# A change to a kernel

A Trainium2 kernel in Tile. Each change is traced through the code before it is run; then its result is given, and at the end why.

## The inputs

From the reference program:

~~~python
D_MODEL = 2048
BATCH = 1
SEQ = 256
DEPTH = 2
CHUNK = 64
N_A_LAYERS = DEPTH // 2
N_B_LAYERS = DEPTH - N_A_LAYERS
RWKV_HEAD = 64
RWKV_HEADS = D_MODEL // RWKV_HEAD
DECAY_LORA = 96
AAA_LORA = 96
MV_LORA = 64
GATE_LORA = 256
N_MIX = 6
LNX_EPS = 1e-5 * RWKV_HEAD
FOX_HEAD = 128
FOX_HEADS = D_MODEL // FOX_HEAD
Q_BLOCK = 128
D_FF = 4 * D_MODEL
RMS_EPS = 1e-6
kernel_name = "rwkv7_fox_yoco_hybrid"
_drawn_inputs = setup_inputs
def setup_inputs(seed: int = 0) -> dict:
    key = jax.random.key(seed)
    ks = iter(jax.random.split(key, 40))
    D = D_MODEL
    nrm = lambda shape, scale: jax.random.normal(next(ks), shape, jnp.float32) * scale
    unif = lambda shape, lo, hi: jax.random.uniform(next(ks), shape, jnp.float32, lo, hi)
    na, nb = N_A_LAYERS, N_B_LAYERS
    return {
        "x": nrm((BATCH, SEQ, D), 1.0),
        "mix_norm": 1.0 + nrm((DEPTH, D), 0.02),
        "ffn_norm": 1.0 + nrm((DEPTH, D), 0.02),
        "final_norm": 1.0 + nrm((D,), 0.02),
        "rwkv_x_mix": unif((na, N_MIX, D), 0.0, 1.0),
        "rwkv_w_rkv": nrm((na, 3, D, D), D ** -0.5),
        "rwkv_w0": unif((na, D), -6.0, -1.0),
        "rwkv_w1": nrm((na, D, DECAY_LORA), D ** -0.5),
        "rwkv_w2": nrm((na, DECAY_LORA, D), 0.5 * DECAY_LORA ** -0.5),
        "rwkv_a0": nrm((na, D), 0.1),
        "rwkv_a1": nrm((na, D, AAA_LORA), D ** -0.5),
        "rwkv_a2": nrm((na, AAA_LORA, D), AAA_LORA ** -0.5),
        "rwkv_v0": nrm((na - 1, D), 0.1),
        "rwkv_v1": nrm((na - 1, D, MV_LORA), D ** -0.5),
        "rwkv_v2": nrm((na - 1, MV_LORA, D), MV_LORA ** -0.5),
        "rwkv_g1": nrm((na, D, GATE_LORA), D ** -0.5),
        "rwkv_g2": nrm((na, GATE_LORA, D), GATE_LORA ** -0.5),
        "rwkv_k_k": 0.85 + nrm((na, D), 0.02),
        "rwkv_k_a": 1.0 + nrm((na, D), 0.02),
        "rwkv_r_k": nrm((na, RWKV_HEADS, RWKV_HEAD), 0.1),
        "rwkv_lnx_w": 1.0 + nrm((na, D), 0.02),
        "rwkv_lnx_b": nrm((na, D), 0.02),
        "rwkv_w_o": nrm((na, D, D), D ** -0.5),
        "kv_norm": 1.0 + nrm((D,), 0.02),
        "w_kvf": nrm((D, 2 * D + FOX_HEADS), D ** -0.5),
        "b_f": nrm((FOX_HEADS,), 0.1),
        "fox_w_q": nrm((nb, D, D), D ** -0.5),
        "fox_w_o": nrm((nb, D, D), D ** -0.5),
        "mlp_w_up": nrm((DEPTH, D, D_FF), D ** -0.5),
        "mlp_w_down": nrm((DEPTH, D_FF, D), D_FF ** -0.5),
    }
def setup_inputs(seed=0):
    import zlib
    import numpy as np
    out = dict(_drawn_inputs(seed))
    spreads = {}
    factors = {'final_norm': 25.468,
     'rwkv_w1': 4.344,
     'rwkv_w2': 4.286,
     'rwkv_k_k': 17.761,
     'rwkv_k_a': 4.313,
     'rwkv_lnx_w': 5.174,
     'rwkv_lnx_b': 4.873,
     'kv_norm': 16.942,
     'b_f': 2.721,
     'ffn_norm': 2.735}
    for name, (base, spread) in spreads.items():
        noise = np.random.default_rng([zlib.crc32(name.encode()), seed]).standard_normal(out[name].shape)
        drawn = base * np.exp(spread * noise) if base else spread * noise
        out[name] = __import__('jax').numpy.asarray(drawn.astype(out[name].dtype))
    for name, factor in factors.items():
        out[name] = (out[name] * factor).astype(out[name].dtype)
    return out
~~~

## The kernel

This version passes the check below. Parts that the changes do not touch are left out, as marked.

~~~python
import math
from contextlib import ExitStack
import numpy as np
import concourse.bass as bass
import concourse.tile as tile
from concourse import mybir
from concourse._compat import with_exitstack
F32 = mybir.dt.float32
F32R = mybir.dt.float32r
F16 = mybir.dt.float16
AF = mybir.ActivationFunctionType
ALU = mybir.AluOpType
PSUM = bass.MemoryType.PSUM
DRAM = bass.MemoryType.DRAM
P = 128
T = 256
D = 2048
KT = D // P
FF = 4 * D
CH = 64
NCH = T // CH
NPAIR = D // P
HEADS = 16
LN_EPS = 1e-5 * 64
RMS_EPS = 1e-6
CDEC = math.exp(-0.5)
NEG = -1.0e30
WK, WRAW, WSP = 4, 3, 3
# ... lines 29 to 35 stand in the diff
    for k, n in d.items():
        r[k] = (o, n)
        o += n
    return r, o
C32_OFF, C32_N = _offsets(C32)
C16_OFF, C16_N = _offsets(C16)
def shape_constants():
    p = np.arange(P)
    q = p % CH
# ... lines 45 to 51 stand in the diff
    c["scan"] = np.tile((np.arange(T) % CH != 0)[None, :], (P, 1))
    c["causal"] = np.where(p[None, :] <= p[:, None], 0.0, NEG)
    a32 = np.concatenate([np.asarray(c[k], np.float32) for k in C32], axis=1)
    e = {}
    for s in range(6):
        b = 1 << s
        m = half & (q[:, None] // (2 * b) == q[None, :] // (2 * b)) & (q[:, None] // b % 2 == 1) \
            & (q[None, :] // b % 2 == 0)
        f = np.eye(P) - m
        e[f"ib{s}"] = np.concatenate([f[0:CH, 0:CH], f[CH:P, CH:P]], axis=0)
        if s == 0:
            e["ib0t"] = np.concatenate([f[0:CH, 0:CH].T, f[CH:P, CH:P].T], axis=0)
    e["ids"] = np.concatenate([np.eye(CH), np.eye(CH)], axis=0)
    a16 = np.concatenate([np.asarray(e[k], np.float16) for k in C16], axis=1)
# ... lines 66 to 74 stand in the diff
}
SHARE_A = {"h": 3, "l": 3}
SHARE_B = {"h": 8, "l": 5}
PLAN_A = {
    "mr": (3.117, 3.255), "gk2": (2.804, 3.767), "prep5": (4.812, 5.199), "gk3": (3.779, 4.774), "gk0": (0.018, 1.0),
    "lw": (1.301, 1.351), "prep1": (2.24, 2.752), "prep7": (5.997, 6.874), "prep3": (3.133, 3.994),
    "prep6": (5.44, 5.729), "la": (-0.073, 0.944), "mv": (5.546, 6.186), "mk": (-0.011, 0.967),
    "prep0": (1.549, 2.333), "prep4": (3.923, 4.327), "prep2": (2.968, 3.282), "lg": (3.551, 4.149),
    "h": (-0.438, 0.641), "gate": (5.522, 6.28), "gk1": (2.069, 2.581), "inv0": (5.268, 6.426), "gr0": (3.9, 4.8),
    "gr1": (4.8, 5.5), "gr2": (5.5, 6.222), "gr3": (6.294, 6.9),
# ... lines 85 to 93 left out
AFTER = {"gate": ["lg"], "mv": [f"gk{g}" for g in range(4)], "mr": [],
         "wo2": ["rec5"], "wo3": ["rec5"], "wo0": ["wo2", "wo3"], "wo1": ["wo2", "wo3"]}
AFTER.update({f"prep{u}": [f"gk{u // 2}", "lw", "la"] for u in range(8)})
# ... lines 97 to 99 left out
def trunk_kernel(ctx: ExitStack, tc: tile.TileContext, xin, vecs, bfv, c32, c16, w_rkv, w1, w2, a1, a2, g1, g2,
                 w_o, w_kvf, fox_q, fox_o, w_up, w_down, out):
    nc = tc.nc
    mm = nc.tensor.matmul
    act = nc.scalar.activation
    V = nc.vector
    G = nc.gpsimd
    dma = nc.sync.dma_start
    ldma = nc.sync.dma_start
    sdma = nc.sync.dma_start
    nc.scalar.preload_act_table_set("natural_log_exp_and_others")
    cpool = ctx.enter_context(tc.tile_pool(name="const", bufs=1))
    wraw = ctx.enter_context(tc.tile_pool(name="wraw", bufs=4))
    wsp = ctx.enter_context(tc.tile_pool(name="wsp", bufs=5))
    big = ctx.enter_context(tc.tile_pool(name="big", bufs=1))
    psm = ctx.enter_context(tc.tile_pool(name="psm", bufs=4, space=PSUM))
    pss = ctx.enter_context(tc.tile_pool(name="pss", bufs=4, space=PSUM))
    dpool = ctx.enter_context(tc.tile_pool(name="scratch", bufs=1, space=DRAM))
    opA = big.tile([P, KT, 2, T], F32R, name="opA")
    opB = big.tile([P, KT, 2, T], F32R, name="opB")
# ... lines 120 to 126 stand in the diff
    dma(vec, vecs)
    k32 = cpool.tile([P, C32_N], F32, name="k32")
    dma(k32, c32)
    k16 = cpool.tile([P, C16_N], F16, name="k16")
    dma(k16, c16)
    bf = cpool.tile([HEADS, 1], F32, name="bf")
    dma(bf, bfv)
    ones = cpool.tile([P, P], F32, name="ones")
    G.memset(ones, 1.0)
    eps_r = cpool.tile([P, 1], F32, name="eps_r")
    G.memset(eps_r, RMS_EPS)
    eps_l = cpool.tile([P, 1], F32, name="eps_l")
    G.memset(eps_l, LN_EPS)
    negv = cpool.tile([P, 2 * KT], F32, name="negv")
    def C(n):
        o, m = (C32_OFF[n] if n in C32_OFF else C16_OFF[n])
        return (k32 if n in C32_OFF else k16)[:, o:o + m]
    def vcol(n, k):
        i = VIX[n] * KT + k
        return vec[:, i:i + 1]
    V.tensor_scalar(negv[:, 0:KT], vec[:, VIX["w0"] * KT:VIX["w0"] * KT + KT], -1.0, None, op0=ALU.mult)
    V.tensor_scalar(negv[:, KT:2 * KT], vec[:, VIX["a0"] * KT:VIX["a0"] * KT + KT], -1.0, None, op0=ALU.mult)
    def cp(n, o, i):
        if ENG[n] == "S":
            nc.scalar.copy(o, i)
        else:
            (V if ENG[n] == "V" else G).tensor_copy(o, i)
    def tt(n, o, a, b, op):
        (V if ENG[n] == "V" else G).tensor_tensor(o, a, b, op=op)
    def side(name):
        return pss.tile([P, 512], F32, tag="side", name=name)
    def bcast(ap, n):
        return ap[:, None, :].to_broadcast([ap.shape[0], n, ap.shape[1]])
    share = {"n": 0, "h": 0, "l": 0}
    def load_split(src, p, nk, n, per=1, wraw=wraw, wsp=wsp):
# ... lines 162 to 164 left out
        for k in range(0, nk, per):
# ... lines 166 to 172 left out
            (G if share["l"] and c % share["l"] == 0 else V).tensor_tensor(
# ... lines 174 to 176 left out
    def mm3(ps, wh, wl, xh, xl, first, last, bank_first=True):
        mm(ps, wh, xh, start=first and bank_first, stop=False, skip_group_check=True)
        mm(ps, wh, xl, start=False, stop=False, skip_group_check=True)
        mm(ps, wl, xh, start=False, stop=last, skip_group_check=True)
    def gemm_steps(w, col, xh, xl, evac, ks=None, ps=None, ready=None):
        ks = list(range(KT)) if ks is None else list(ks)
        if ps is None:
            ps = []
        fresh = not ps
        if fresh:
            ps += [psm.tile([P, 2, T], F32, tag="mm", name="mm") for _ in range(2)]
        for k0 in ks[::2]:
            hl = load_split(w[k0 * P:(k0 + 2) * P, col:col + 512].rearrange("(k p) n -> p k n", p=P), P, 2, 512)
            for kk in range(2):
                k = k0 + kk
                assert ready is None or ready(k)
                h, lo = hl[kk]
                for m in range(4):
                    mm3(ps[m // 2][:, m % 2, :], h[:, m * P:(m + 1) * P], lo[:, m * P:(m + 1) * P],
                        xh[:, k, :], xl[:, k, :], k == ks[0] and fresh, k == KT - 1, m % 2 == 0)
                yield
        if evac is not None:
# ... lines 199 to 201 left out
    def gemm_wide(w, col, x, name, pool, wpools, evac):
        wide["n"] += 1
        ps = [(psm if wide["n"] % 2 else pss).tile([P, 512], F32, tag="mm" if wide["n"] % 2 else "side", name="mmw")
              for _ in range(4)]
        for k0 in range(0, KT, WK):
            hl = load_split(w[k0 * P:(k0 + WK) * P, col:col + 512].rearrange("(k p) n -> p k n", p=P), P, WK, 512, 2,
                            *wpools)
            for kk in range(WK):
                k = k0 + kk
                h, lo = hl[kk]
                for m in range(4):
                    mm(ps[m], h[:, m * P:(m + 1) * P], x[:, k].rearrange("p h t -> p (h t)"), start=k == 0, stop=False,
                       skip_group_check=True)
                    mm(ps[m][:, 0:T], lo[:, m * P:(m + 1) * P], x[:, k, 0, :], start=False, stop=k == KT - 1,
                       skip_group_check=True)
# ... lines 217 to 223 left out
        for _ in gemm_steps(*args, **kw):
            pass
    def play(plan, streams, finished):
        order = sorted((b + (e - b) * (j + 0.5) / (streams[n][1] + 1), i, n)
                       for i, (n, (b, e)) in enumerate(plan.items()) for j in range(streams[n][1] + 1))
        for _, _, n in order:
            if n not in finished:
                assert all(m in finished for m in AFTER.get(n, ())), n
                if next(streams[n][0], finished) is finished:
                    finished.add(n)
# ... lines 234 to 243 left out
    def chain(*gens):
        for g in gens:
            yield from g
    class Norm:
        def __init__(self, pool, name):
            self.pool, self.name = pool, name
            self.acc = pool.tile([P, 2, T], F32, tag="nacc", name="nacc")
            self.first, self.tail = True, []
        def add(self, kp, last=False):
            xs = xT[:, 2 * kp:2 * kp + 2, :]
            if last:
                self.tail.append(self.pool.tile([P, 2, T], F32, tag="nsq", name="nsq"))
                act(self.tail[-1], xs, AF.Square)
            elif self.first:
                act(self.acc, xs, AF.Square)
                self.first = False
            else:
                sq = self.pool.tile([P, 2, T], F32, tag="nsq", name="nsq")
                act(sq, xs, AF.Square)
                G.tensor_tensor(self.acc, self.acc, sq, op=ALU.add)
        def ln(self):
            ps = side("nps")[:, 0:T]
            parts = [self.acc[:, 0, :], self.acc[:, 1, :]]
            if self.tail:
                a, b = self.tail
                V.tensor_tensor(a, a, b, op=ALU.add)
                V.tensor_tensor(a[:, 0, :], a[:, 0, :], a[:, 1, :], op=ALU.add)
                parts.append(a[:, 0, :])
            for j, t in enumerate(parts):
                mm(ps, ones, t, start=j == 0, stop=j == len(parts) - 1)
            self.l = self.pool.tile([P, T], F32, tag="nln", name="nln")
            act(self.l, ps, AF.Ln, bias=eps_r, scale=1.0 / D)
        def power(self, e, tag, scale=None):
            r = self.pool.tile([P, T], F32, tag=tag, name=tag)
            act(r, self.l, AF.Exp, scale=e)
            if scale is not None:
                V.tensor_scalar(r, r, scale, None, op0=ALU.mult)
            return r
    def operand(gain, kp, oh, ol):
        for k in (2 * kp, 2 * kp + 1):
            act(oh[:, k, :], xT[:, k, :], AF.Copy, scale=vcol(gain, k))
            V.scalar_tensor_tensor(ol[:, k, :], xT[:, k, :], vcol(gain, k), oh[:, k, :].bitcast(F32),
                                   op0=ALU.mult, op1=ALU.subtract)
    def split(src, oh, ol, gp=False):
        nc.scalar.copy(oh, src)
        (G if gp else V).tensor_tensor(ol, src, oh.bitcast(F32), op=ALU.subtract)
    def mlp(layer, norm, pool, wpools, a, b, final):
        r2 = None
        for c in range(FF // D):
            for g in range(4):
                def up_evac(i, t, g=g):
                    act(t, t, AF.Relu)
                    s = pool.tile([P, 2, T], F32, tag="ms", name="ms", bufs=3)
                    G.tensor_tensor(s, t, t, op=ALU.mult)
                    k = 4 * g + 2 * i
                    split(s, b[:, k:k + 2, 0, :], b[:, k:k + 2, 1, :])
                gemm_wide(w_up[layer], c * D + g * 512, a, "mt", pool, wpools, up_evac)
                if r2 is None:
                    norm.ln()
                    r2 = norm.power(-1.0, "nr2")
            for g in range(4):
                def down_evac(i, t, g=g, c=c):
                    k = 4 * g + 2 * i
                    V.tensor_tensor(t, t, bcast(r2, 2), op=ALU.mult)
                    xs = xT[:, k:k + 2, :]
                    end = c == FF // D - 1
                    (V if end and g == 3 else G).tensor_tensor(xs, xs, t, op=ALU.add)
                    if end:
                        final(2 * g + i)
                gemm_wide(w_down[layer, c * D:(c + 1) * D, :], g * 512, b, "mt", pool, wpools, down_evac)
    HA, HB = slice(0, 64), slice(64, 128)
# ... lines 315 to 323 stand in the diff
    def c3(t):
        return t.rearrange("p (c t) -> p c t", c=NCH)
    def c8(t):
        if len(t.shape) == 3:
            return t.rearrange("p q (c t) -> p (q c) t", c=NCH)
        return t.rearrange("p q c t -> p (q c) t")
    evpool = ctx.enter_context(tc.tile_pool(name="evac", bufs=2))
    def evac_copy(t, b, ps):
        cp(f"ev{b}", t, ps)
    def spill_evac(dst, g):
        def ev(b, ps):
            t = evpool.tile([P, 2, T], F32, tag="ev", name="ev")
            evac_copy(t, b, ps)
            sdma(dst[2 * g + b], fl(t))
        return ev
    ipctx, ppctx = ExitStack(), ExitStack()
    ip = ipctx.enter_context(tc.tile_pool(name="inv", bufs=1, reuse_waits="tile"))
    pp = ppctx.enter_context(tc.tile_pool(name="proj", bufs=1, reuse_waits="tile"))
    hT = pp.tile([P, KT, T + 1], F32, name="hT")
    dT = xT
    G.memset(hT[:, :, 0:1], 0.0)
    gh = pp.tile([P, 2, T], F32, name="gh")
    rs = gh[:, 0, :]
# ... lines 347 to 356 stand in the diff
    def on(n):
        return lambda k: k % MIX[n][0] < MIX[n][1]
    def h_d(k):
        V.scalar_tensor_tensor(hT[:, k, 1:], xT[:, k, :], vcol("mix0", k), rs, op0=ALU.mult, op1=ALU.mult)
        (V if on("h")(k) else G).tensor_tensor(dT[:, k, :], hT[:, k, 0:T], hT[:, k, 1:], op=ALU.subtract)
    def h_steps():
        for k in range(KT):
            h_d(k)
            mixed["h"] = k + 1
            yield
    def mix(n, k, fast):
        assert k < mixed["h"]
        xs = pp.tile([P, T], F32, tag="xs", name="xs", bufs=3)
        if fast:
            V.scalar_tensor_tensor(xs, dT[:, k, :], vcol(f"xm{n}", k), hT[:, k, 1:], op0=ALU.mult, op1=ALU.add)
        else:
            act(xs, dT[:, k, :], AF.Copy, scale=vcol(f"xm{n}", k))
            G.tensor_tensor(xs, xs, hT[:, k, 1:], op=ALU.add)
        return xs
    def mix_steps(n, oh, ol, fast):
        for k in range(KT):
            split(mix(n, k, fast(k)), oh[:, k, :], ol[:, k, :], ENG["mixl"] == "G")
            mixed[n] = k + 1
            yield
    def lora_in(n, w, rank, nk, fast, done):
        nm = (rank + P - 1) // P
        ps = side("lps").rearrange("p (m t) -> p m t", m=2)
        for k0 in range(0, KT, nk):
            raw = wraw.tile([P, nk, rank], F32, tag="wr", name="wr")
            dma(raw, w[k0 * P:(k0 + nk) * P, :].rearrange("(k p) n -> p k n", p=P))
            for kk in range(nk):
                k = k0 + kk
                xs = mix(n, k, fast(k))
                for m in range(nm):
                    c0, c1 = m * P, min(rank, (m + 1) * P)
                    mm(ps[0:c1 - c0, m, :], raw[:, kk, c0:c1], xs, start=k == 0 and m == 0, stop=k == KT - 1,
                       skip_group_check=True)
                yield
        done(ps)
    def sigmoid_tail(o, e):
        act(e, e, AF.Ln, bias=ones[0:e.shape[0], 0:1])
        act(o, e, AF.Exp, scale=-1.0)
    th = pp.tile([96, T], F32, name="th")
    ah = pp.tile([96, T], F32, name="ah")
    def w_done(ps):
        act(th, ps[0:96, 0, :], AF.Exp, scale=-2.0)
        sigmoid_tail(th, th)
        V.tensor_scalar(th, th, 2.0, -1.0, op0=ALU.mult, op1=ALU.add)
    def a_done(ps):
        nc.scalar.copy(ah, ps[0:96, 0, :])
    def g_done(ps):
        act(gh, ps, AF.Exp, scale=-1.0)
        sigmoid_tail(gh, gh)
    def gate_steps():
        for g in range(4):
            raw = wraw.tile([P, 2, 512], F32, tag="wr", name="wr")
            dma(raw, g2[:, 512 * g:512 * g + 512].rearrange("(k p) n -> p k n", p=P))
            ev = spill_evac(s_g, g)
            for b in range(2):
                ps = psm.tile([P, 2, T], F32, tag="mm", name="mmg")
                for m in range(2):
                    c = (2 * b + m) * P
                    for kk in range(2):
                        mm(ps[:, m, :], raw[:, kk, c:c + P], gh[:, kk, :], start=kk == 0 and m == 0, stop=kk == 1,
                           skip_group_check=True)
                ev(b, ps)
                yield
    onesr = cpool.tile([P, P], F32R, name="onesr")
    V.tensor_copy(onesr, C("onesbd"))
    def head_sum(name, pool, x):
        h = pool.tile([P, 2 * T], F32R, tag="hsh", name="hsh", bufs=1)
        lo = pool.tile([P, 2 * T], F32R, tag="hsl", name="hsl", bufs=1)
        cp(name + "h", h, fl(x))
        tt(name + "l", lo, fl(x), h.bitcast(F32), ALU.subtract)
        ps = side(name)
        mm(ps, onesr, h, start=True, stop=False)
        mm(ps, onesr, lo, start=False, stop=True)
        return ps
    kraw = {}
    def k_evac(g):
        def ev(b, ps):
            t = pp.tile([P, 2, T], F32, tag="kr", name="kr", bufs=4)
# ... lines 439 to 443 left out
    def prep_steps(u):
        p0 = 2 * u
        if u % 2 == 0:
            g = u // 2
            for n, w in (("w", w2), ("a", a2)):
                wa[n] = pp.tile([96, 512], F32, tag=f"{n}2", name=f"{n}2", bufs=1)
                dma(wa[n], w[:, 512 * g:512 * g + 512])
        def tmp(tag, bufs=1):
            return pp.tile([P, 2, T], F32, tag=tag, name=tag, bufs=bufs)
        cs, a = tmp("cs"), tmp("ka")
        kr = kraw[u]
        kk, sq = tmp("kkk"), tmp("ksq")
        for q in range(2):
            act(kk[:, q, :], kr[:, q, :], AF.Copy, scale=vcol("kk", p0 + q))
        act(sq, kk, AF.Square)
        ss = head_sum("kss", pp, sq)
        V.tensor_scalar(fl(sq), ss, 1e-24, None, op0=ALU.max)
        yield
        for w, x, bias, dst in ((wa["w"], th, 0, cs), (wa["a"], ah, KT, a)):
            ps = side("lo2").rearrange("p (m t) -> p m t", m=2)
            for m in range(2):
                c = (2 * (u % 2) + m) * P
                mm(ps[:, m, :], w[:, c:c + P], x, start=m == 0, stop=True, skip_group_check=True)
            for m in range(2):
                i = bias + p0 + m
                act(dst[:, m, :], ps[:, m, :], AF.Exp, scale=-1.0, bias=negv[:, i:i + 1])
            sigmoid_tail(dst, dst)
            yield
        act(sq, sq, AF.Ln)
        act(sq, sq, AF.Exp, scale=-0.5)
        tt("kkn", kk, kk, sq, ALU.mult)
        for m in range(2):
            V.tensor_tensor_scan(cs[:, m, :], C("scan"), cs[:, m, :], 0.0, op0=ALU.mult, op1=ALU.add)
        yield
        e1 = pp.tile([P, 2 * NCH, CH + 1], F32, tag="ke", name="ke")
        G.memset(e1[:, :, 0:1], 1.0)
        act(e1[:, :, 1:CH + 1], c8(cs), AF.Exp, scale=-CDEC)
        cp("wcc", WC[:, p0:p0 + 2, :], e1[:, :, CH].rearrange("p (q c) -> p q c", q=2))
        sdma(s_e3[u].rearrange("p (c t) -> p c t", t=CH), e1[:, :, 1:CH + 1])
        e2 = cs
        act(e2, cs, AF.Exp, scale=CDEC)
        k2 = tmp("kk2")
        for q in range(2):
            V.tensor_scalar(k2[:, q, :], a[:, q, :], -1.0, vcol("ka", p0 + q), op0=ALU.add, op1=ALU.mult)
        V.scalar_tensor_tensor(k2, k2, 1.0, kr, op0=ALU.add, op1=ALU.mult)
        sdma(s_k2[u], fl(k2))
        yield
        at = sq
# ... lines 492 to 501 stand in the diff
        def t16(tag, bufs=2):
            return ip.tile([P, 8, CH], F16, tag=tag, name=tag, bufs=bufs)
        def quad(ps, lhs, rhs, start=True):
            for c in range(8):
                for hs in (HA, HB):
                    mm(ps[hs, c, :], lhs[hs, c, :], rhs[hs, c, :] if len(rhs.shape) == 3 else rhs[hs], start=start,
                       stop=True, skip_group_check=True)
        def prod(lhs, rhs, name):
            ps = side(name).rearrange("p (c t) -> p c t", t=CH)
# ... lines 511 to 535 stand in the diff
        cl, chh, X, Y = t16("cl"), t16("chh"), t16("X"), t16("Y")
        tt("chh", chh, bh, bcast(C("ids"), 8), ALU.add)
        V.tensor_tensor(X, prod(chh, C("ids"), "i0"), bcast(C("ib0"), 8), op=ALU.mult)
        tt("y0", Y, chh, bcast(C("ib0t"), 8), ALU.mult)
        yield
        tt("cl", cl, cn, bh, ALU.subtract)
        for s in range(1, 6):
            t1 = t16("t1")
            V.tensor_tensor(t1, prod(chh, X, "i1"), bcast(C(f"ib{s}"), 8), op=ALU.mult)
            yield
            xp, yp = prod(Y, t1, "i2"), prod(t1, Y, "i3")
            X, Y = t16("X"), t16("Y")
            cp("xc", X, xp)
            cp("yc", Y, yp)
            yield
        ps = side("i4").rearrange("p (c t) -> p c t", t=CH)
        for c in range(8):
            for first, lhs in ((True, chh), (False, cl)):
                for hs in (HA, HB):
                    mm(ps[hs, c, :], lhs[hs, c, :], X[hs, c, :], start=first, stop=not first, skip_group_check=True)
        t1 = t16("t1")
        V.tensor_tensor(t1, bcast(C("ids"), 8), ps, op=ALU.subtract)
        yield
        ps = prod(t1, Y, "i5")
        Yf = ip.tile([P, 8, CH], F32, tag="cn", name="Yf", bufs=2)
# ... lines 561 to 567 stand in the diff
        return gemm_steps(w_rkv[0], 512 * g, opAH, opAL, spill_evac(s_r, g), ready=lambda k: k < mixed[0])
    def gv(g):
        return gemm_steps(w_rkv[2], 512 * g, opBH, opBL, spill_evac(s_v, g), ready=lambda k: k < mixed[2])
    streams = {"h": (h_steps(), KT), "mk": (mix_steps(1, opBH, opBL, on("k")), KT), "mr": (mix_steps(0, opAH, opAL, on("r")), KT),
               "mv": (mix_steps(2, opBH, opBL, on("v")), KT), "lw": (lora_in(3, w1, 96, 8, on("w"), w_done), KT),
               "la": (lora_in(4, a1, 96, 8, on("a"), a_done), KT), "lg": (lora_in(5, g1, 256, 4, on("g"), g_done), KT),
               "gate": (gate_steps(), 8)}
    for g in range(4):
        streams[f"gk{g}"], streams[f"gr{g}"], streams[f"gv{g}"] = (gk(g), KT), (gr(g), KT), (gv(g), KT)
    for u in range(U):
        streams[f"prep{u}"], streams[f"inv{u}"] = (prep_steps(u), PREP), (inv_steps(u), INV)
    share.update(SHARE_A)
    play(PLAN_A, streams, finished)
# ... lines 581 to 691 stand in the diff
        st = rp.tile([P, 8], F32, tag="st", name="st")
        V.tensor_reduce(st, y3, axis=mybir.AxisListType.X, op=ALU.add)
        V.tensor_scalar(st, st, 1.0 / 64, None, op0=ALU.mult)
        tt("ctr", y3, y3, st[:, :, None].to_broadcast([P, 8, CH]), ALU.subtract)
        sq = rp.tile([P, 8, CH], F32, tag="hsh", name="ysq", bufs=1)
        act(sq, y3, AF.Square)
        var = rp.tile([P, 8], F32, tag="var", name="var")
        V.tensor_reduce(var, sq, axis=mybir.AxisListType.X, op=ALU.add)
# ... lines 700 to 724 stand in the diff
            xr = mp.tile([P, 2, T], F32, tag="mt", name="xr", bufs=3)
            ldma(xr, xsrc[:, 2 * kp:2 * kp + 2, :])
            if g >= 2:
                part = mp.tile([P, 2, T], F32, tag="ms", name="part", bufs=3)
                ldma(fl(part), s_p[kp])
                G.tensor_tensor(xr, xr, part, op=ALU.add)
            V.tensor_tensor(xT[:, 2 * kp:2 * kp + 2, :], ps, xr, op=ALU.add)
            norm.add(kp)
            operand("ffn0", kp, opBH, opBL)
        return o_evac
    po = [[], []]
    for u in range(U):
        streams[f"rec{u}"] = (rec_steps(u), REC)
    for i in range(2):
        streams[f"wo{i}"] = (gemm_steps(w_o, 512 * i, opAH, opAL, None, range(0, 12), po[i]), 12)
        streams[f"wo{2 + i}"] = (gemm_steps(w_o, 1024 + 512 * i, opAH, opAL, spill_evac(s_p, 2 + i), range(0, 12)), 12)
# ... lines 741 to 748 left out
    def after0(kp):
        norm2.add(kp)
        operand("kvn", kp, opBH, opBL)
    with tc.tile_pool(name="mraw0", bufs=WRAW, reuse_waits="tile") as mr, \
            tc.tile_pool(name="msp0", bufs=WSP, reuse_waits="tile") as ms, \
            tc.tile_pool(name="mlp0", bufs=2, reuse_waits="tile") as mp:
        for g in range(4):
            gemm_group(w_o, 512 * g, opAH, opAL, o_evac_for(g), range(12, 16), po[g] if g < 2 else None)
# ... lines 757 to 759 left out
    with tc.tile_pool(name="fox", bufs=2, reuse_waits="tile") as fp:
# ... lines 761 to 763 left out
        hl = load_split(w_kvf[:, 2 * D:2 * D + HEADS].rearrange("(k p) n -> p k n", p=P), P, KT, HEADS, KT)
        zp = side("zp")[0:HEADS, 0:T]
        for k in range(KT):
            mm3(zp, *hl[k], opBH[:, k, :], opBL[:, k, :], k == 0, k == KT - 1)
# ... lines 768 to 771 left out
        V.tensor_tensor(z, zp, rkv[0:HEADS, :], op=ALU.mult)
        V.tensor_scalar(z, z, bf, None, op0=ALU.add)
        V.tensor_scalar(za, z, -1.0, None, op0=ALU.mult)
        V.tensor_tensor(za, z, za, op=ALU.max)
        act(za, za, AF.Exp, scale=-1.0)
        act(za, za, AF.Ln, bias=ones[0:HEADS, 0:1])
        V.scalar_tensor_tensor(z, z, 0.0, za, op0=ALU.min, op1=ALU.subtract)
        V.memset(za, 1.0)
        cum = fp.tile([HEADS, T], F32, name="cum", bufs=1)
        V.tensor_tensor_scan(cum, za, z, 0.0, op0=ALU.mult, op1=ALU.add)
        ctp = side("ctp")
        for b in range(2):
            nc.tensor.transpose(ctp[:, b * HEADS:(b + 1) * HEADS], cum[:, b * P:(b + 1) * P],
                                C("ident")[0:HEADS, 0:HEADS])
        V.tensor_copy(cT.rearrange("p b h -> p (b h)"), ctp[:, 0:2 * HEADS])
        dma(s_c, cum)
        for g in range(4):
            def k_ev(b, ps, g=g):
                m = 4 * g + 2 * b
                V.tensor_tensor(kT[:, m:m + 2, :], ps, bcast(rkv, 2), op=ALU.mult)
            gemm_group(w_kvf, 512 * g, opBH, opBL, k_ev)
        rT = fp.tile([P, 2], F32, name="rT", bufs=1)
        rps = side("rT")
        for i in range(2):
            nc.tensor.transpose(rps[:, i * P:(i + 1) * P], rkv[:, i * P:(i + 1) * P], C("ident"))
        V.tensor_copy(rT, rps.rearrange("p (i n) -> p i n", n=P)[:, 0:2, 0])
        for g in range(4):
            ps = [psm.tile([P, 512], F32, tag="mm", name="mmv") for _ in range(2)]
            for k0 in range(0, KT, 2):
                c = D + 512 * g
                hl = load_split(w_kvf[k0 * P:(k0 + 2) * P, c:c + 512].rearrange("(k p) n -> p k n", p=P), P, 2, 512)
                for kk in range(2):
                    k = k0 + kk
                    for i in range(2):
                        t = slice(i * P, (i + 1) * P)
                        mm(ps[i], opBH[:, k, t], hl[kk][0], start=k == 0, stop=False)
                        mm(ps[i], opBL[:, k, t], hl[kk][0], start=False, stop=False)
                        mm(ps[i], opBH[:, k, t], hl[kk][1], start=False, stop=k == KT - 1)
# ... lines 810 to 815 left out
        def head_steps(h):
# ... lines 817 to 819 left out
            G.tensor_tensor(csb[:, 0:P], csb[:, P:2 * P], C("causal"), op=ALU.subtract)
            G.tensor_tensor(csb[:, 2 * P:3 * P], csb[:, 2 * P:3 * P], C("causal"), op=ALU.subtract)
            sp = side("sp")
# ... lines 823 to 843 left out
                nc.tensor.transpose(tp[:, i * P:(i + 1) * P], lg[:, i * P:(i + 1) * P], C("ident"))
# ... lines 845 to 874 left out
        for g in range(4):
            def fo_evac(b, ps, g=g):
                kp = 2 * g + b
                xs = xT[:, 2 * kp:2 * kp + 2, :]
# ... lines 879 to 886 left out
    with tc.tile_pool(name="mlp1", bufs=2, reuse_waits="tile") as mp, \
            tc.tile_pool(name="mraw1", bufs=WRAW, reuse_waits="tile") as mr, \
            tc.tile_pool(name="msp1", bufs=WSP, reuse_waits="tile") as ms:
# ... lines 890 to 897 left out
        for kp in range(KT // 2):
            xs = xT[:, 2 * kp:2 * kp + 2, :]
# ... lines 900 to 945 left out
~~~

## The check

Each version is built for the chip and then run in the instruction-level simulator with its race detector on. The run must end, and the outputs must be finite and agree with the reference within bounds. A version can fail by a data race, a semaphore race, a deadlock, NaN or inf, wrong values, a read of memory that it has not written, or a refusal by the build. The simulator fills memory that was never written with NaN and refuses most reads of bytes that still belong to an earlier tile. Tile gives a tile its slot at its first write; tiles of one tag take their slots in the order in which the code first writes them, while other ready work may be reordered; a deadlock over slots is found when the kernel is built.

## Change 1, to the kernel above

~~~diff
--- before.py
+++ after.py
@@ -29,7 +29,7 @@
 VEC = ["mix0", "mix1", "ffn0", "ffn1", "fin", "kvn", "xm0", "xm1", "xm2", "xm3", "xm4", "xm5",
        "w0", "a0", "kk", "ka", "rk", "lnw", "lnb"]
 VIX = {n: i for i, n in enumerate(VEC)}
-C32 = {"ident": 128, "mle": 64, "mlt": 64, "nmlt": 64, "onesbd": 128, "scan": 256, "causal": 128}
+C32 = {"ident": 128, "mle": 64, "mgt": 64, "nmlt": 64, "onesbd": 128, "scan": 256, "causal": 128}
 C16 = {"ib0t": 64, "ids": 64, "ib0": 64, "ib1": 64, "ib2": 64, "ib3": 64, "ib4": 64, "ib5": 64}
 def _offsets(d):
     o, r = 0, {}
@@ -45,7 +45,7 @@
     c = {}
     c["ident"] = np.eye(P)
     c["mle"] = (q[:, None] <= np.arange(CH)[None, :])
-    c["mlt"] = (q[:, None] < np.arange(CH)[None, :])
+    c["mgt"] = (q[:, None] > np.arange(CH)[None, :])
     c["nmlt"] = -(q[:, None] < np.arange(CH)[None, :]).astype(np.float32)
     half = (p[:, None] // CH == p[None, :] // CH)
     c["onesbd"] = half
@@ -66,9 +66,9 @@
     return np.ascontiguousarray(a32), np.ascontiguousarray(a16)
 ENG = {
     "kssh": "S", "kssl": "V", "bsh": "S", "bsl": "V", "ev0": "S", "ev1": "V", "mixl": "V", "kkn": "G", "wcc": "G",
-    "kka": "V", "bka": "G", "bkb": "V", "bh": "S", "chh": "V", "cl": "G", "y0": "G", "yc": "S", "xc": "S", "ra": "G",
-    "vt": "S", "bks": "G", "bkt": "S", "sw": "V", "zt": "V", "ua": "S", "ub": "S", "yt": "V", "ctr": "V", "yea": "G",
-    "yeb": "V", "ybv": "V", "ygt": "G",
+    "kka": "V", "bka": "G", "bkb": "V", "bh": "S", "chh": "V", "cl": "G", "y0": "G", "yc": "S", "xc": "S", "ra": "V", "dg": "V", "at": "S", "pa": "S", "pz": "S", "bt": "S", "kt": "S", "uc": "V", "sc": "V", "yn": "V",
+    "vt": "S", "yt": "V", "ctr": "V",
+    "ybv": "V", "ygt": "G",
 }
 MIX = {
     "h": (2, 0), "k": (2, 2), "r": (2, 2), "v": (3, 1), "w": (3, 3), "a": (2, 0), "g": (3, 3),
@@ -120,7 +120,7 @@
     opAH, opAL, opBH, opBL = opA[:, :, 0, :], opA[:, :, 1, :], opB[:, :, 0, :], opB[:, :, 1, :]
     xT = big.tile([P, KT, T], F32, name="xT")
     xsrc = xin.rearrange("(k p) t -> p k t", p=P)
-    XG = ((0, 5), (5, 10), (10, 14), (14, 16))
+    XG = ((0, 4), (4, 8), (8, 12), (12, 16))
     for k0, k1 in XG:
         dma(xT[:, k0:k1, :], xsrc[:, k0:k1, :])
     vec = cpool.tile([P, len(VEC) * KT], F32, name="vec")
@@ -315,9 +315,8 @@
     U = NPAIR // 2
     def scratch(name, w=2 * T):
         return dpool.tile([U, P, w], F32, name=name)
-    s_r, s_v, s_g, s_k2, s_e3, s_at, s_y, s_zk, s_p = (scratch(f"s_{n}")
-                                                 for n in ("r", "v", "g", "k2", "e3", "at", "y", "zk", "p"))
-    s_bk = scratch("s_bk", 2 * NCH * P)
+    s_r, s_v, s_g, s_k2, s_e3, s_at, s_b, s_k, s_y, s_p = (
+        scratch(f"s_{n}") for n in ("r", "v", "g", "k2", "e3", "at", "b", "k", "y", "p"))
     WC = cpool.tile([P, NPAIR, NCH], F32, name="WC")
     def fl(t):
         return t.rearrange("p a b -> p (a b)") if len(t.shape) == 3 else t.rearrange("p a b c -> p (a b c)")
@@ -347,10 +346,12 @@
     ps = side("hps")[:, 0:T]
     for i, (k0, k1) in enumerate(XG):
         sq = hT[:, k0:k1, 1:]
-        act(sq, xT[:, k0:k1, :], AF.Square)
-        part = pp.tile([P, T], F32, tag="xs", name="part", bufs=3)
-        V.tensor_reduce(part, sq.rearrange("p k t -> p t k"), axis=mybir.AxisListType.X, op=ALU.add)
-        mm(ps, ones, part, start=i == 0, stop=i == 3)
+        if i % 2 == 0:
+            act(sq, xT[:, k0:k1, :], AF.Square)
+        else:
+            V.tensor_tensor(sq, xT[:, k0:k1, :], xT[:, k0:k1, :], op=ALU.mult)
+        for k in range(k0, k1):
+            mm(ps, ones, hT[:, k, 1:], start=k == 0, stop=k == KT - 1)
     act(rs, ps, AF.Ln, bias=eps_r, scale=1.0 / D)
     act(rs, rs, AF.Exp, scale=-0.5)
     mixed = {"h": 0, 0: 0, 1: 0, 2: 0}
@@ -492,10 +493,10 @@
         V.scalar_tensor_tensor(c8(at), c8(kk), -1.0, e1[:, :, 0:CH], op0=ALU.mult, op1=ALU.mult)
         sdma(s_at[u], fl(at))
         tt("kka", kk, kk, a, ALU.mult)
-        bk = pp.tile([P, 2, NCH, P], F32, tag="bk", name="bk")
-        tt("bka", c8(bk[:, :, :, 64:128]), c8(k2), c8(e2), ALU.mult)
-        tt("bkb", c8(bk[:, :, :, 0:64]), c8(kk), c8(e2), ALU.mult)
-        sdma(s_bk[u], fl(bk))
+        for n, x, dst in (("bkb", kk, s_b), ("bka", k2, s_k)):
+            t = tmp("bk", 2)
+            tt(n, t, x, e2, ALU.mult)
+            sdma(dst[u], fl(t))
         yield
     PREP = 6
     def inv_steps(u):
@@ -511,25 +512,14 @@
             quad(ps, lhs, rhs)
             return ps
         AT = ip.tile([P, 8, CH], F32, tag="AT", name="AT")
-        BK = ip.tile([P, 8, P], F32, tag="BKi", name="BKi")
+        Bt = ip.tile([P, 8, CH], F32, tag="Bt", name="Bt")
         ldma(AT.rearrange("p c t -> p (c t)"), s_at[u])
-        ldma(BK.rearrange("p c t -> p (c t)"), s_bk[u])
-        yield
-        gb = side("g1b").rearrange("p (c t) -> p c t", t=CH)
-        gk = side("g1k").rearrange("p (c t) -> p c t", t=CH)
-        for c in range(8):
-            for hs in (HA, HB):
-                mm(gb[hs, c, :], BK[hs, c, 0:64], AT[hs, c, :], start=True, stop=True, skip_group_check=True)
-            for hs, ho in ((HA, HB), (HB, HA)):
-                mm(gk[ho, c, :], BK[hs, c, 64:128], AT[hs, c, :], start=True, stop=True, skip_group_check=True)
-            if c == 3:
-                yield
+        ldma(Bt.rearrange("p c t -> p (c t)"), s_b[u])
+        yield
+        ga = side("g1").rearrange("p (c t) -> p c t", t=CH)
+        quad(ga, Bt, AT)
         cn = ip.tile([P, 8, CH], F32, tag="cn", name="cn", bufs=2)
-        V.tensor_tensor(cn, gb, bcast(C("nmlt"), 8), op=ALU.mult)
-        yield
-        zk = ip.tile([P, 8, CH], F32, tag="zk", name="zk")
-        V.tensor_tensor(zk, gk, bcast(C("mlt"), 8), op=ALU.mult)
-        sdma(s_zk[u], zk.rearrange("p c t -> p (c t)"))
+        V.tensor_tensor(cn, ga, bcast(C("nmlt"), 8), op=ALU.mult)
         bh = t16("bh")
         cp("bh", bh, cn)
         yield
@@ -561,7 +551,7 @@
         V.tensor_tensor(Yf, Y, ps, op=ALU.add)
         sdma(s_y[u], Yf.rearrange("p c t -> p (c t)"))
         yield
-    INV = 17
+    INV = 15
     def gk(g):
         return gemm_steps(w_rkv[1], 512 * g, opBH, opBL, k_evac(g), ready=lambda k: k < mixed[1])
     def gr(g):
@@ -581,111 +571,112 @@
     ppctx.close()
     rpctx = ExitStack()
     rp = rpctx.enter_context(tc.tile_pool(name="rec", bufs=2, reuse_waits="tile"))
-    ye = rp.tile([P, 8, P], F32, name="ye", bufs=1)
-    G.memset(ye, 0.0)
     def rec_steps(u):
         p0 = 2 * u
-        RA = xT[:, 8 * (u % 2):8 * (u % 2) + 8, :].rearrange("p (q c) t -> p q c t", q=2)
-        BK = rp.tile([P, 2, NCH, P], F32, tag="BK", name="BK", bufs=1)
-        L2 = rp.tile([P, 2, NCH, T], F32, tag="L2", name="L2", bufs=1)
-        Yf = rp.tile([P, 2, NCH, CH], F32, tag="yf", name="yf", bufs=2)
-        Tt = rp.tile([P, 2, NCH, 2, CH], F32, tag="Tt", name="Tt", bufs=2)
+        I2 = ((HA, HB, C("ident")[HA, 0:64]), (HB, HA, C("ident")[HB, 64:128]))
+        def t64(name, bufs=2):
+            return rp.tile([P, 8, CH], F32, tag=name, name=name, bufs=bufs)
+        def c64(name):
+            return side(name).rearrange("p (c t) -> p c t", t=CH)
         def ld(tag, s, bufs=1):
             t = rp.tile([P, 2, T], F32, tag=tag, name=tag, bufs=bufs)
             ldma(fl(t), s[u])
             return t
-        ve = rp.tile([P, 2 * T + CH], F32, tag="v", name="v", bufs=1)
-        v = ve[:, CH:]
-        ldma(v, s_v[u])
-        ldma(ve[:, 0:CH], s_v[u][:, 2 * T - CH:])
-        bks = s_bk[u].rearrange("p (c x y) -> p c x y", x=2, y=CH)
-        ldma(c8(BK[HA]), bks[HA].rearrange("p c x y -> p c (x y)"))
+        def q(dst, lhs, rhs, start=True):
+            mm(dst, lhs, rhs, start=start, stop=True, skip_group_check=True)
+        mats = xT[:, 8 * (u % 2):8 * (u % 2) + 8, :].rearrange("p (x c) t -> p x (c t)", x=4)
+        mats = mats.rearrange("p x (c t) -> p x c t", t=CH)
+        bT, kT_, gb, gk = (mats[:, i] for i in range(4))
+        a8, b8, k8, yf = (c8(ld(n, s)) for n, s in (("a", s_at), ("b", s_b), ("k", s_k), ("yf", s_y)))
+        v = ld("v", s_v)
+        r, e3, k2 = ld("r", s_r), ld("e3", s_e3), ld("k2", s_k2)
+        gt = ld("gt", s_g)
+        yield
+        ra, dg = t64("ra"), t64("dg")
+        tt("ra", ra, c8(r), c8(e3), ALU.mult)
+        tt("dg", dg, bcast(C("ids"), 8), WC[:, p0:p0 + 2, :].rearrange("p q c -> p (q c)")[:, :, None]
+           .to_broadcast([P, 8, CH]), ALU.mult)
+        zp, ap = c64("zkt"), c64("at")
+        for c in range(8):
+            for hs, _, i in I2:
+                q(zp[hs, c, :], a8[hs, c, :], k8[hs, c, :])
+                q(ap[hs, c, :], a8[hs, c, :], i)
+        zkT, aT = t64("zkT", 1), t64("aT", 1)
+        V.tensor_tensor(zkT, zp, bcast(C("mgt"), 8), op=ALU.mult)
+        cp("at", aT, ap)
+        yield
+        ap, zp = c64("pa"), c64("pz")
+        for c in range(8):
+            for hs, ho, _ in I2:
+                q(ap[hs, c, :], aT[hs, c, :], yf[hs, c, :])
+                q(zp[ho, c, :], zkT[hs, c, :], yf[hs, c, :])
+        aY, zY = t64("aY"), t64("zY")
+        cp("pa", aY, ap)
+        cp("pz", zY, zp)
+        yield
+        vp, gbp, gkp = c64("vt"), c64("g2b"), c64("g2k")
+        v8, vT = c8(v), t64("vT")
+        for c in range(8):
+            for hs, ho, i in I2:
+                q(vp[ho, c, :], v8[hs, c, :], i)
+        cp("vt", vT, vp)
+        for c in range(8):
+            for hs, ho, _ in I2:
+                q(gbp[hs, c, :], b8[hs, c, :], ra[hs, c, :])
+                q(gkp[ho, c, :], k8[hs, c, :], ra[hs, c, :])
+        V.tensor_tensor(gb, gbp, bcast(C("mle"), 8), op=ALU.mult)
+        V.tensor_tensor(gk, gkp, bcast(C("mle"), 8), op=ALU.mult)
+        yield
+        bp, kp = c64("bt"), c64("kt")
+        for c in range(8):
+            for hs, ho, _ in I2:
+                q(bp[hs, c, :], b8[hs, c, :], dg[hs, c, :])
+                q(kp[ho, c, :], k8[hs, c, :], dg[hs, c, :])
+        cp("bt", bT, bp)
+        cp("kt", kT_, kp)
+        yield
         for i in range(2):
-            ldma(c8(BK[HB, :, :, i * CH:(i + 1) * CH]), bks[HB, :, 1 - i, :])
-        r, e3, k2 = ld("r", s_r), ld("e3", s_e3), ld("k2", s_k2)
-        sat, szk = (s[u].rearrange("p (c t) -> p c t", t=CH) for s in (s_at, s_zk))
-        ldma(c8(RA)[HA, :, 0:64], sat[HA])
-        ldma(c8(RA)[HB, :, 0:64], szk[HB])
-        ldma(c8(RA)[HA, :, 192:256], szk[HA])
-        ldma(c8(RA)[HB, :, 192:256], sat[HB])
-        ldma(fl(Yf), s_y[u])
-        gt = ld("gt", s_g)
-        if u < 2:
-            G.memset(c8(RA[HA, :, :, 128:192]), 0.0)
-            G.memset(c8(RA[HB, :, :, 64:128]), 0.0)
-        G.memset(Tt[HA, :, 0, 0, :], 0.0)
-        G.memset(Tt[HB, :, 0, 1, :], 0.0)
-        yield
-        tt("ra", c8(RA[HA, :, :, 64:128]), c8(r[HA]), c8(e3[HA]), ALU.mult)
-        tt("ra", c8(RA[HB, :, :, 128:192]), c8(r[HB]), c8(e3[HB]), ALU.mult)
-        Tf = Tt.rearrange("p q c h n -> p (q c) h n")
-        for q in range(2):
-            vt = c3(side("vt"))
-            for c in range(NCH):
-                w = (4 * q + c) * CH
-                nc.tensor.transpose(vt[:, c, :], ve[:, w:w + 2 * CH], C("ident"))
-            cp("vt", Tt[HB, q, :, 0, :], vt[HB, :, 0:64])
-            if q == 0:
-                cp("vt", Tf[HA, 0:3, 1, :], vt[HA, 1:4, 64:128])
-                cp("vt", Tf[HA, 7, 1, :], vt[HA, 0, 64:128])
-            else:
-                cp("vt", Tf[HA, 3:7, 1, :], vt[HA, :, 64:128])
-            yield
-        ga, gb = (side(n).rearrange("p (c t) -> p c t", t=CH) for n in ("g2a", "g2b"))
-        B8, R8, L8 = c8(BK), c8(RA), c8(L2)
-        for c in range(8):
-            mm(ga[:, c, :], B8[HA, c, :], R8[HA, c, 64:128], start=True, stop=True, skip_group_check=True)
-            mm(gb[:, c, :], B8[HB, c, :], R8[HB, c, 128:192], start=True, stop=True, skip_group_check=True)
-        V.tensor_tensor(L8[:, :, 64:128], ga, bcast(C("mle"), 8), op=ALU.mult)
-        yield
-        V.tensor_tensor(L8[:, :, 128:192], gb, bcast(C("mle"), 8), op=ALU.mult)
-        for q in range(2):
-            tt("bks", BK[:, q], BK[:, q], WC[:, p0 + q, :, None].to_broadcast([P, NCH, P]), ALU.mult)
-        yield
-        for q in range(2):
-            bkt = c3(side("bkt"))
-            for c in range(NCH):
-                nc.tensor.transpose(bkt[:, c, :], BK[:, q, c, :], C("ident"))
-            cp("bkt", L2[:, q].rearrange("p c (x y) -> p c x y", x=4)[:, :, 0::3, :],
-                           bkt.rearrange("p c (x y) -> p c x y", x=2))
-            yield
-        for q in range(2):
-            V.scalar_tensor_tensor(k2[:, q, :], r[:, q, :], vcol("rk", p0 + q), k2[:, q, :], op0=ALU.mult, op1=ALU.mult)
+            V.scalar_tensor_tensor(k2[:, i, :], r[:, i, :], vcol("rk", p0 + i), k2[:, i, :], op0=ALU.mult, op1=ALU.mult)
         bs = head_sum("bs", rp, k2)
-        bv = rp.tile([P, 2, T], F32, tag="bv", name="bv", bufs=1)
-        V.tensor_tensor(fl(bv), bs, v, op=ALU.mult)
-        yield
-        yt = rp.tile([P, 2, NCH, CH], F32, tag="yt", name="yt", bufs=1)
-        def halves(dst, lhs, ca, cb, start):
-            for q in range(2):
-                for h, col in ((0, ca), (1, cb)):
-                    hs = HA if (col // CH) % 2 == 0 else HB
-                    mm(dst[hs, q, :], lhs[:, q, c, col:col + CH], Tt[:, q, c, h, :], start=start and q == 0,
-                       stop=True, skip_group_check=True)
+        bv = rp.tile([P, 2 * T], F32, tag="bv", name="bv", bufs=2)
+        V.tensor_tensor(bv, bs, fl(v), op=ALU.mult)
+        yield
+        yt = rp.tile([P, 2, NCH, CH], F32, tag="yt", name="yt", bufs=2)
+        S = None
         for c in range(NCH):
-            zt = rp.tile([P, 2, CH], F32, tag="zt", name="zt", bufs=2)
-            bank = side("zyus").rearrange("p (x q n) -> p x q n", x=4, q=2)
-            zp, yp, up, sp = (bank[:, i] for i in range(4))
-            halves(zp, RA, 0, 192, True)
-            halves(yp, RA, 64, 128, False)
-            if c < NCH - 1:
-                sw = rp.tile([P, 2, P], F32, tag="sw", name="sw", bufs=1)
-                tt("sw", sw, Tt[:, :, c].rearrange("p q h v -> p q (h v)"),
-                   WC[:, p0:p0 + 2, c:c + 1].to_broadcast([P, 2, P]), ALU.mult)
-            cp("zt", zt, zp)
-            yield
-            for q in range(2):
-                for hs in (HA, HB):
-                    mm(up[hs, q, :], Yf[hs, q, c, :], zt[hs, q, :], start=False, stop=True, skip_group_check=True)
-            cp("ua", Tt[HA, :, c, 0, :], up[HA])
-            cp("ub", Tt[HB, :, c, 1, :], up[HB])
-            yield
-            if c < NCH - 1:
-                halves(sp, L2, 0, 192, False)
-            halves(yp, L2, 64, 128, False)
-            if c < NCH - 1:
-                for h, hs in enumerate((HA, HB)):
-                    V.tensor_tensor(Tt[hs, :, c + 1, h, :], sp[hs], sw[hs, :, 64 * h:64 * h + 64], op=ALU.add)
+            last = c == NCH - 1
+            bank = side("usy")[:, 0:384].rearrange("p (x q n) -> p x q n", x=3, q=2)
+            up, sp, yp = (bank[:, i] for i in range(3))
+            for j in range(2):
+                k = 4 * j + c
+                for hs, ho, _ in I2:
+                    first = j == 0
+                    q(up[ho, j, :], zY[hs, k, :], vT[hs, k, :], first)
+                    if not last:
+                        q(sp[ho, j, :], kT_[hs, k, :], vT[hs, k, :], False)
+                    q(yp[ho, j, :], gk[hs, k, :], vT[hs, k, :], False)
+            if S is not None:
+                for j in range(2):
+                    k = 4 * j + c
+                    for hs, _, _ in I2:
+                        q(up[hs, j, :], aY[hs, k, :], S[hs, j, :], False)
+                for j in range(2):
+                    k = 4 * j + c
+                    for hs, _, _ in I2:
+                        if not last:
+                            q(sp[hs, j, :], dg[hs, k, :], S[hs, j, :], False)
+                        q(yp[hs, j, :], ra[hs, k, :], S[hs, j, :], False)
+            ut = rp.tile([P, 2, CH], F32, tag="ut", name="ut", bufs=2)
+            cp("uc", ut, up)
+            yield
+            for lhs, dst in ((bT, sp), (gb, yp)):
+                if not (last and lhs is bT):
+                    for j in range(2):
+                        for hs, _, _ in I2:
+                            q(dst[hs, j, :], lhs[hs, 4 * j + c, :], ut[hs, j, :], False)
+            if not last:
+                S = rp.tile([P, 2, CH], F32, tag="S", name="S", bufs=2)
+                cp("sc", S, sp)
             cp("yt", yt[:, :, c, :], yp)
             yield
         y3 = yt.rearrange("p q c v -> p (q c) v")
@@ -700,25 +691,22 @@
         yield
         act(var, var, AF.Ln, bias=eps_l, scale=1.0 / 64)
         act(var, var, AF.Exp, scale=-0.5)
-        vb = var[:, :, None].to_broadcast([P, 8, CH])
-        tt("yea", ye[HB, :, 0:64], y3[HB], vb[HB], ALU.mult)
-        tt("yeb", ye[HA, :, 64:128], y3[HA], vb[HA], ALU.mult)
-        yield
-        for q in range(2):
-            p = p0 + q
-            yp = c3(side("yp"))
-            for c in range(NCH):
-                nc.tensor.transpose(yp[:, c, :], ye[:, 4 * q + c, :], C("ident"))
-            y = rp.tile([P, NCH, CH], F32, tag="y", name="y", bufs=2)
-            lw, lb = vcol("lnw", p), vcol("lnb", p)
-            act(y[HA], yp[HA, :, 64:128], AF.Identity, scale=lw[HA], bias=lb[HA])
-            act(y[HB], yp[HB, :, 0:64], AF.Identity, scale=lw[HB], bias=lb[HB])
-            yf = y.rearrange("p c t -> p (c t)")
-            tt("ybv", yf, yf, bv[:, q, :], ALU.add)
-            tt("ygt", yf, yf, gt[:, q, :], ALU.mult)
-            split(yf, opAH[:, p, :], opAL[:, p, :])
-            yield
-    REC = 24
+        tt("yn", y3, y3, var[:, :, None].to_broadcast([P, 8, CH]), ALU.mult)
+        yield
+        yp = c64("yp")
+        for c in range(8):
+            for hs, _, i in I2:
+                q(yp[hs, c, :], y3[hs, c, :], i)
+        y = rp.tile([P, 2, T], F32, tag="y", name="y", bufs=1)
+        for j in range(2):
+            act(y[:, j, :], yp[:, 4 * j:4 * j + 4, :].rearrange("p c t -> p (c t)"), AF.Identity,
+                scale=vcol("lnw", p0 + j), bias=vcol("lnb", p0 + j))
+        tt("ybv", fl(y), fl(y), bv, ALU.add)
+        yield
+        tt("ygt", fl(y), fl(y), fl(gt), ALU.mult)
+        split(y, opAH[:, p0:p0 + 2, :], opAL[:, p0:p0 + 2, :])
+        yield
+    REC = 18
     def o_evac_for(g):
         def o_evac(b, ps):
             kp = 2 * g + b
~~~

### Trace

1. The diff, hunk by hunk.
- Constants: `mlt` becomes `mgt` (q > column), width 64.
- `ENG`: new keys `dg, at, pa, pz, bt, kt, uc, sc, yn`; `ra` moves to V.
- `XG`: four groups of four.
- DRAM scratch: `s_zk`, `s_bk` removed; `s_b`, `s_k` added.
- First norm: squares written into `hT[:, k, 1:]`, 16 matmuls into side tile `hps`.
- `prep_steps`: tag `bk`, bufs 2, stored to `s_b`, `s_k`.
- `inv_steps`: tile `Bt`, one side tile `g1`, `INV = 15`.
- `rec_steps`: rewritten; side tiles `zkt, at, pa, pz, vt, g2b, g2k, bt, kt, usy, yp`; `mats` aliases `xT`; new `rec` tags; `REC = 18`.

2. Names. Every `cp`/`tt` key in the new code (`ra, dg, at, pa, pz, vt, bt, kt, uc, sc, yt, ctr, yn, ybv, ygt, bka, bkb`) is in `ENG`. The PSUM readers `at, pa, pz, bt, kt, vt` are S and `uc, sc, yt` are V, so GpSimd reads no PSUM. `mgt` is in `C32` and in `shape_constants`; the removed reader of `mlt` was `zk`.

3. First norm. ScalarE squares k 0..3 and 8..11, VectorE 4..7 and 12..15. `start=k == 0`, `stop=k == 15`: one group over 256 columns. `hT[:, k, 1:]` starts at element 257k+1, a multiple of 4 bytes. `h_d(k)` overwrites it only with `rs`, which derives from the finished sum. Closed.

4. Scratch names. `s_b[u]` and `s_k[u]` are written in `prep{u}` as `kk*e2` and `k2*e2`, the former halves of `bk`. `inv` loads `s_b[u]` where it loaded `s_bk[u]`. `quad(ga, Bt, AT)` repeats the former `gb` matmuls: HA operands to partitions 0..63, HB operands to 64..127, each its own column range, nothing accumulated.

5. Yield counts. Prep: 1+2+1+1+1 = 6 = `PREP`. Inv: load 1, `bh` 1, `y0` 1, loop 10, `t1` 1, `Yf` 1 = 15; the two removed yields give 17−2. Rec: load, `zkT`, `aY`, `gb`, `bT`, `bv` = 6; chunks 4×2 = 8; `var` 1; `yn`, `ybv`, final 3; total 18 = `REC`. The plan times for stage B are left out.

6. Side slots. Four bufs. `vp, gbp, gkp` are live together at most three, and each is read before the next yield. `usy` is held across one yield and then released with no further side tile needed. No slot cycle shows.

7. Row tiles into one bank, before the chunk loop. The Trainium skill, TensorE page, states that a matmul's row tile comes from the operands' start partition and its column tile from the output's, and that matmuls in distinct row groups run concurrently. The Trainium skill, PSUM page, states that two TensorE writes from different row tiles into one bank × quadrant collide and that software must separate them. Is any tile written on the same partitions by both row tiles?
- `zp`/`ap` (`zkt`, `at`): row HA to partitions HA, row HB to HB.
- `pa`: hs to hs. `pz`, `vt`, `g2k`, `kt`: row HA always to HB, row HB always to HA.
- `g2b`, `bt`, final `yp`: hs to hs.
Each quadrant of each of these banks has a single row tile writing it. No collision here.

8. The bank `usy`, c = 0. One tile holds `up` (columns 0..127), `sp` (128..255), `yp` (256..383). First loop, j = 0: row HA writes `up[HB,0]` with `first` true, clearing bits on quadrants 2,3, then `sp[HB,0]`, `yp[HB,0]`; row HB does the same on quadrants 0,1. For j = 1 no start is set, the bits are clear, the writes overwrite. The written-bits are correct. `S is None`, so `cp("uc", ut, up)` follows. The next matmuls, `q(dst[hs, j, :], lhs[hs, 4 * j + c, :], ut[hs, j, :], False)`, are row HA to partitions HA, the other row tile for those quadrants. They read `ut`, and `ut` is copied from `up`, whose last write is `up[HA,1]`. Two more row-HB writes follow it, `sp[HA,1]` and `yp[HA,1]`. The VectorE read shares their bank and is serialized after them by Tile's bank tracking between engines, so at c = 0 the chain through `ut` gives an order.

9. The bank `usy`, c = 1. The first loop ends, for k = 5, with `q(up[ho, j, :], zY[hs, k, :], vT[hs, k, :], first)`, the `sp` write and `q(yp[ho, j, :], gk[hs, k, :], vT[hs, k, :], False)` at hs = HB: operands start at partition 64, output on partitions 0..63. `S` is now set, and the next instruction is `q(up[hs, j, :], aY[hs, k, :], S[hs, j, :], False)` at hs = HA, k = 1: operands start at partition 0, output on partitions 0..63 of the same bank. These are tiles (64,0) and (0,0), consecutive on the TensorE queue, on quadrants 0,1.

10. Does anything separate them? The second matmul waits for `S`, written by `cp("sc", S, sp)` of c = 0 from the previous `usy` tile. That copy depends on no matmul of c = 1. `aY` is older still. No other engine touches the new tile between the two loops. Matmuls start and finish in program order, but that does not stop two row tiles from overlapping, and Tile gives two TensorE instructions queue order only. The semaphore on `S` can be met before the first loop is issued. The same holds on quadrants 2,3, where `up[HB]` gets row HA and then row HB, accumulating into the same bytes. No line closes this: an unsynchronised pair of row tiles on one bank × quadrant.

11. c = 2 and c = 3 repeat the pair; at c = 3 the `sp` writes drop out, while `up` and `yp` keep both row tiles. The removed `halves` used operands over all 128 partitions, and the only 64-row writes into its bank `zyus` followed `cp("zt", zt, zp)`. That cross-engine wait is gone with it.

12. Values, briefly. `zkT[t,s] = a_t·k_s` for s < t; `zY = zk·Y`, `aY = A·Y`, so `up = zYᵀv + aYᵀS`, matching the former `Yᵀ(AᵀS + zkᵀv)`. `dg` is diagonal in `WC`, so `bT`, `kT_` are scaled transposes and `dgᵀS` is the decay. Head A sits on HA in `yt`, so the identity matmul returns channels to their partitions for `lnw`. No value fault is seen.

13. `mats`. Units of equal parity share `xT[:, 0:8]` or `[8:16]`, four matrices of 512 floats; all partitions of each are written before the chunk loop reads them.

14. Space in `rec`: eight single 2 KiB loads, eight double tags of 2 KiB less `zkT`/`aT` single; the pool total beside the unseen lines cannot be formed, so a refusal remains possible.

15. Weighing. Names, counts, written-bits and values close. The pair in steps 9 and 10 is present at c = 1 of every unit, first in `rec0`, with no wait between the row tiles. A build refusal for space or for this bank use would come earlier but is not shown. The forecast is a PSUM bank conflict reported as a data race.

Verdict before the run: it fails with a data race (chance of passing: 14 in 100).

### Result

The version failed with a data race.

~~~text
PsumBankConflict: PSUM bank conflict (core 0): PE WRITE(usy_4978) and the earlier PE WRITE(usy_4978) both use PSUM bank 7, partitions 0-31, and nothing orders them: the earlier instruction is PE instruction #3794 and engine PE is only synchronized with PE instructions through #3718. PSUM collision: two Tensor Engine matmuls from different row tiles (stationary operands at SBUF partitions 64 and 0, tiling mode 64x64) write the same PSUM bank quadrant (partitions 0-63 and 0-63) without ordering. The PE array runs different row tiles of one tiling mode concurrently; on trn2 this is NRT error 1004 (PSUM_COLLISION) at 4 or more fp32 columns per matmul and silently wrong sums at 1-2 columns.
Prior Instruction I-4990 :  PE Matmult out=[dt.float32@usy_4978_set+320:[[512, 64], [1, 64]]] in=[dt.float32@vT_4749_set+33088:[[512, 64], [1, 64]], dt.float32@xT_78_set+264000:[[4096, 64], [1, 64]]] start_tensor_calc=False stop_tensor_calc=True tile_size=(64, 64) tile_position=(64, 0) 
Current Instruction I-4991 :  PE Matmult wait:S[DVE_49]>=426 out=[dt.float32@usy_4978_set:[[512, 64], [1, 64]]] in=[dt.float32@S_4937_set:[[128, 64], [1, 64]], dt.float32@aY_4742_set+64:[[512, 64], [1, 64]]] start_tensor_calc=False stop_tensor_calc=True tile_size=(64, 64) tile_position=(0, 0) 
~~~

## Trying a fix

Steps 9 and 10 found it. Instruction I-4990 is the write to `yp[HA,1]` (`usy` offset 320, rows at 64); I-4991 is the write to `up[HA,0]` (offset 0, rows at 0). Repair: one row tile per quadrant, by uncrossing the seven `ho` outputs.

~~~diff
--- before.py
+++ after.py
@@ -610,5 +610,5 @@
             for hs, ho, _ in I2:
                 q(ap[hs, c, :], aT[hs, c, :], yf[hs, c, :])
-                q(zp[ho, c, :], zkT[hs, c, :], yf[hs, c, :])
+                q(zp[hs, c, :], zkT[hs, c, :], yf[hs, c, :])
         aY, zY = t64("aY"), t64("zY")
         cp("pa", aY, ap)
@@ -619,10 +619,10 @@
         for c in range(8):
             for hs, ho, i in I2:
-                q(vp[ho, c, :], v8[hs, c, :], i)
+                q(vp[hs, c, :], v8[hs, c, :], i)
         cp("vt", vT, vp)
         for c in range(8):
             for hs, ho, _ in I2:
                 q(gbp[hs, c, :], b8[hs, c, :], ra[hs, c, :])
-                q(gkp[ho, c, :], k8[hs, c, :], ra[hs, c, :])
+                q(gkp[hs, c, :], k8[hs, c, :], ra[hs, c, :])
         V.tensor_tensor(gb, gbp, bcast(C("mle"), 8), op=ALU.mult)
         V.tensor_tensor(gk, gkp, bcast(C("mle"), 8), op=ALU.mult)
@@ -632,5 +632,5 @@
             for hs, ho, _ in I2:
                 q(bp[hs, c, :], b8[hs, c, :], dg[hs, c, :])
-                q(kp[ho, c, :], k8[hs, c, :], dg[hs, c, :])
+                q(kp[hs, c, :], k8[hs, c, :], dg[hs, c, :])
         cp("bt", bT, bp)
         cp("kt", kT_, kp)
@@ -652,8 +652,8 @@
                 for hs, ho, _ in I2:
                     first = j == 0
-                    q(up[ho, j, :], zY[hs, k, :], vT[hs, k, :], first)
+                    q(up[hs, j, :], zY[hs, k, :], vT[hs, k, :], first)
                     if not last:
-                        q(sp[ho, j, :], kT_[hs, k, :], vT[hs, k, :], False)
-                    q(yp[ho, j, :], gk[hs, k, :], vT[hs, k, :], False)
+                        q(sp[hs, j, :], kT_[hs, k, :], vT[hs, k, :], False)
+                    q(yp[hs, j, :], gk[hs, k, :], vT[hs, k, :], False)
             if S is not None:
                 for j in range(2):
~~~

Each head's `zY`, `vT`, `gk` and `kT_` now stay on the partitions of that head, so every matmul into `usy` goes from `hs` to `hs` and each quadrant has one row tile. The first write at j = 0 still clears both halves. Sizes, counts and yields are unchanged. The remaining risk is a fault after c = 1 of `rec0` that the race hid, in values or in left-out lines. Chance of passing: 87 in 100.

The patched version passed the check.

The run confirms that the patched version has no fault the check can see; it was not run on a chip. The patch cures the fault: each quadrant of `usy` gets one row tile, and no wait is added. It gives up only the crossed placement of `zY`, `vT`, `gk` and `kT_`. Another engine's read of `usy` between the two loops would also separate the tiles, with more order. The seven edits were tested together.

## Why change 1 failed

The rule comes from the message and from the Trainium skill, page "PSUM — Partial Sum Buffer": different row tiles must not write one bank quadrant at once, and software must separate them. At 64 columns a chip raises error 1004 when the two writes overlap, so the harm is real.

In the kernel before the change, `halves` used 128-partition operands, and the 64-row writes into the bank `zyus` waited for `cp("zt", zt, zp)`.

The trace in hindsight. Steps 9 and 10 decided it.

Step 14 is false in "eight single 2 KiB loads". The calls to `ld` are `a, b, k, yf, v, r, e3, k2, gt`, which makes nine. Its count of double tags is also off: the printed 2 KiB tags with two buffers are `ra, dg, aY, zY, vT, bv, yt`, seven, beside the single `zkT` and `aT`. Its space doubt is settled, since the build succeeded.

Step 5 leaves the stage B plan open, whose lines are left out; the patched version passed with them unchanged. Step 8's ordering at c = 0 rested on Tile's bank tracking, and it agrees with the first report coming at c = 1. The pair on quadrants 2,3 in step 10 was not reported, and the patched version lacks it. The values in step 12 were not run to the end for the failing version. The patched version forms the same products on other partitions, and its outputs passed.

To carry over. When a change lets several matmuls with operands of fewer than 128 partitions write one PSUM bank, list for each 32-partition quadrant the start partitions of the operands that write it. Where two differ and the matmuls are of one tiling mode, find a wait that can be met only after the earlier matmul has finished, or an explicit drain between them, because TensorE queue order does not separate such row tiles. A wait on a matmul queued after the earlier one also serves, since matmuls finish in program order. Without either, give each quadrant of the bank one row tile, as the patch did, or give each row tile its own PSUM tile.
